# A change to a kernel

A Trainium2 kernel in raw Bass. Each change is traced through the code before it is run; then its result is given, and at the end why.

## The inputs

From the reference program:

~~~python
D_MODEL = 1024
BATCH = 1
SEQ = 512
DEPTH = 1
DEC_BATCH = 8
DEC_SEQ = 8
PAST_LEN = 2048
PAGE_SIZE = 128
D_MIX = D_MODEL
A_HEADS = 4
A_DK = 128
A_DV = 128
A_WIDTH = A_HEADS * A_DV
B_HEADS = 8
B_DH = 64
B_WIDTH = B_HEADS * B_DH
IDX_HEADS = 16
IDX_DIM = 64
TOPK_MAX = 256
ROPE_THETA = 500000.0
B_ROT = B_DH // 4
IDX_ROT = IDX_DIM // 4
HGRN_CHUNK = 64
Q_BLOCK = 128
LN_EPS = 1e-5
ALPHA = (2.0 * DEPTH) ** 0.25
BETA = (8.0 * DEPTH) ** -0.25
IN_WIDTHS = (A_HEADS * A_DK, A_HEADS * A_DK, A_WIDTH, A_WIDTH,
             B_WIDTH, B_WIDTH, B_WIDTH, B_WIDTH,
             IDX_HEADS * IDX_DIM, IDX_DIM, IDX_HEADS)
IN_OFFSETS = tuple(sum(IN_WIDTHS[: i + 1]) for i in range(len(IN_WIDTHS) - 1))
D_IN = sum(IN_WIDTHS)
kernel_name = "hymba_hgrn2_dsa_deepnorm_step"
_drawn_inputs = setup_inputs
def setup_inputs(seed: int = 0) -> dict:
    key = jax.random.key(seed)
    ks = jax.random.split(key, 16)
    n_pages = PAST_LEN // PAGE_SIZE
    n_used = DEC_BATCH * n_pages
    n_pool = (n_used * 5) // 4
    f32 = jnp.float32
    nrm = lambda k, shape, s: s * jax.random.normal(k, shape, f32)
    page_table = jax.random.permutation(ks[0], n_pool)[:n_used].reshape(DEC_BATCH, n_pages).astype(jnp.int32)
    return {
        "x_prompt": nrm(ks[1], (BATCH, SEQ, D_MODEL), 1.0),
        "x_sample": nrm(ks[2], (DEC_BATCH, DEC_SEQ, D_MODEL), 1.0),
        "cache_k": nrm(ks[3], (n_pool, DEPTH, PAGE_SIZE, B_HEADS, B_DH), 1.0),
        "cache_v": nrm(ks[4], (n_pool, DEPTH, PAGE_SIZE, B_HEADS, B_DH), 1.0),
        "cache_kidx": nrm(ks[5], (n_pool, DEPTH, PAGE_SIZE, IDX_DIM), 1.0),
        "state_hgrn": nrm(ks[6], (DEPTH, DEC_BATCH, A_HEADS, A_DK, A_DV), 0.5),
        "page_table": page_table,
        "w_in": nrm(ks[7], (DEPTH, D_MODEL, D_IN), D_MODEL ** -0.5),
        "hgrn_lb_logits": nrm(ks[8], (DEPTH + 1, A_HEADS * A_DK), 0.5),
        "hgrn_norm_g": 1.0 + nrm(ks[9], (DEPTH, A_DV), 0.02),
        "idx_norm_g": 1.0 + nrm(ks[10], (DEPTH, IDX_DIM), 0.02),
        "idx_norm_b": nrm(ks[11], (DEPTH, IDX_DIM), 0.02),
        "w_out": nrm(ks[12], (DEPTH, D_MIX, D_MODEL), BETA * D_MIX ** -0.5),
        "ln_g": 1.0 + nrm(ks[13], (DEPTH, D_MODEL), 0.02),
        "ln_b": nrm(ks[14], (DEPTH, D_MODEL), 0.02),
    }
def setup_inputs(seed=0):
    import zlib
    import numpy as np
    out = dict(_drawn_inputs(seed))
    spreads = {}
    factors = {'cache_k': 3.409,
     'cache_v': 2.709,
     'cache_kidx': 2.885,
     'hgrn_norm_g': 23.886,
     'idx_norm_b': 2.765,
     'ln_g': 7.447,
     'ln_b': 7.844}
    for name, (base, spread) in spreads.items():
        noise = np.random.default_rng([zlib.crc32(name.encode()), seed]).standard_normal(out[name].shape)
        drawn = base * np.exp(spread * noise) if base else spread * noise
        out[name] = __import__('jax').numpy.asarray(drawn.astype(out[name].dtype))
    for name, factor in factors.items():
        out[name] = (out[name] * factor).astype(out[name].dtype)
    return out
~~~

## The kernel

This version passes the check below. Parts that the changes do not touch are left out, as marked.

~~~python
from contextlib import ExitStack
import numpy as np
import concourse.bass as bass
from concourse import mybir
ALU = mybir.AluOpType
ACT = mybir.ActivationFunctionType
F32 = mybir.dt.float32
BF16 = mybir.dt.bfloat16
I32 = mybir.dt.int32
U8 = mybir.dt.uint8
AX = mybir.AxisListType
P = 128
D = 1024
SEQ = 512
NSEQ, NNEW = 8, 8
NS = NSEQ * NNEW
TOK = SEQ + NS
NT = SEQ // P
KC = D // P
HA = 4
HB, DH = 8, 64
HI = 16
PAGE, NPG = 128, 16
PAST = PAGE * NPG
W2 = HB * DH
LS = PAST + NS
# ... lines 27 to 79 left out
class Tally:
    def __init__(self, eng, sem, n=0):
        self.eng, self.sem, self.n = eng, sem, n
    def add(self, ins):
        ins.then_inc(self.sem, 1)
        self.n = self.n + 1
    def wait(self):
        self.eng.wait_ge(self.sem, self.n)
    def link(self, ins):
        self.add(ins)
        self.wait()
def hybrid_step(nc, x_prompt, x_sample, cache_k, cache_v, cache_kidx, state_hgrn, page_table,
# ... lines 92 to 99 left out
    with ExitStack() as ctx:
        def sb(name, shape, dt=F32):
            return ctx.enter_context(nc.sbuf_tensor(name, shape, dt))
        def sem(name):
            return ctx.enter_context(nc.semaphore(name))
        def sems(name, n):
            return [sem(f"{name}{i}") for i in range(n)]
        ident = sb("ident", [P, P])
# ... lines 108 to 121 left out
        qT = late[:, 4 * TOK:8 * TOK].rearrange("p (c n) -> p c n", c=4)
# ... lines 123 to 125 left out
        v_tok = sb("v_tok", [P, NT + 1, W2])
        bias_s = sb("bias_s", [NS, LS], BF16)
# ... lines 128 to 132 left out
        at = [0]
# ... lines 134 to 138 left out
        psum = ctx.enter_context(nc.psum_tensor("banks", [P, 8, 512], F32))
        at[0] = 0
# ... lines 141 to 156 left out
        at[0] = LOADED
# ... lines 158 to 164 left out
        S = carve(LS)[0:NS]
        newbias = carve(NS)[0:NS]
        SP = {b: bias_p[:, POFF[b]:POFF[b] + (b + 1) * P] for b in (1, 2, 3)}
        kiwi_f = relu_s[0][0:80, 0:TOK]
# ... lines 169 to 179 left out
        x_in, x_half = sems("x_in", NT + 1), sems("x_half", 2)
        x_tr, x_ev = sem("x_tr"), sem("x_ev")
        w_got = sems("w_got", 2)
        proj, proj_ev = sem("proj"), sem("proj_ev")
        var_ok, std_ok, kin_ok = sem("var_ok"), sem("std_ok"), sem("kin_ok")
        act_own, dve_own, pool_own = sem("act_own"), sem("dve_own"), sem("pool_own")
        roped = sem("roped")
        wrep_ok = sem("wrep_ok")
# ... lines 188 to 194 stand in the diff
        kw, kw_out = sem("kw"), sem("kw_out")
        wseq_ok, rel, relu_ok, comb, rel_n, relun_ok, comb_n = (sem("wseq_ok"), sem("rel"), sem("relu_ok"), sem("comb"),
# ... lines 197 to 208 left out
        GB_, IA_, GA_ = 6, 7, 8
# ... lines 210 to 218 left out
        EARLY = [(1, NT), (1, QT0), (2, NT), (1, QT0 + 1)]
        LATER = tiles(1, QT0 + 2, NT) + tiles(2, QT0, NT)
        ORDER = EARLY + LATER + tiles(3, 0, NT + 1) + tiles(4, 0, NT + 1) + [(5, NT)] + tiles(5, 0, NT)
# ... lines 222 to 226 left out
        TURNS = [("k", 0), ("k", 1), ("q", NT), ("k", 2), ("k", 3), ("k", NT)] + [("q", t) for t in range(NT)]
        TURN_NO = {x: n for n, x in enumerate(TURNS)}
        TURN_AT = {NT: TURNS[0:1], 0: TURNS[1:2], 1: TURNS[2:4], 2: TURNS[4:5], 3: TURNS[5:6]}
        STORES = 3 * (NT + 1) * 16
        at[0] = 0
# ... lines 232 to 236 left out
        ia, ga = aT[:, :, 0:W2], aT[:, :, W2:D]
        probs = [carve(2 * P) for _ in range(2)]
        pT = [carve(2 * P) for _ in range(2)]
        probs_n, pT_n, acc = carve(P), carve(P), carve(P)
        assert at[0] <= LOADED
        at[0] = LOADED
# ... lines 243 to 246 left out
        at[0] = SCORES
        v_buf = [carve(4 * W2).rearrange("p (g n) -> p g n", n=W2) for _ in range(2)]
        masks = carve(W2).bitcast(BF16)
        mark, marks_t, low = (carve(32) for _ in range(3))
        row_sums = [carve(32) for _ in range(2)]
        qst = arena[:, 23040:23040 + 2 * W2]
        assert qst.shape == q32.shape and SCORES + LS + NS <= 23040
        pick4 = runs[:, 0:256].bitcast(BF16)
        tops = [runs[:, 256 + a * P:256 + (a + 1) * P].rearrange("p (g n) -> p g n", g=4) for a in range(2)]
        sums_t = runs[:, 512:544]
        qbd = ga[:, NT]
        qdiag = [ga[:, 2 + a].rearrange("p (e b q) -> p e b q", e=16, b=4) for a in range(2)]
# ... lines 259 to 263 left out
        qbd_v = qbd.rearrange("p (s j n) -> p s j n", s=NSEQ, j=4)
        spare = wbuf[:, 1].rearrange("p c n -> p (c n)")
        kg = [spare[:, b * 2048:(b + 1) * 2048] for b in range(2)]
        kg_v = [v.rearrange("p (i e c) -> p e i c", i=4, c=32) for v in kg]
        k_in, v_in = sems("k_in", 2), sems("v_in", 2)
# ... lines 269 to 281 stand in the diff
        NG = 4 * NSEQ
        FEATURES = [4, 5, 6, 7, 0, 1, 2, 3]
# ... lines 284 to 286 left out
        assert len(UNITS) == NG
        FILLS = ([(GB_, t) for t in range(NT + 1)] + [("f", i, h) for i in FEATURES[:4] for h in range(2)]
                 + [(IA_, t) for t in range(NT + 1)] + [("f", i, h) for i in FEATURES[4:] for h in range(2)]
                 + [(GA_, t) for t in range(NT + 1)])
# ... lines 291 to 297 left out
        def page_loads(e, cache, buf, arrived, n):
            for i in range(4):
# ... lines 300 to 305 stand in the diff
        at[0] = KEEP2
        xr = [carve(D) for _ in range(2)]
        assert at[0] <= LOADED
        at[0] = LOADED
        fg, pairs, qE = (carve(4 * TOK).rearrange("p (h n) -> p h n", h=HA) for _ in range(3))
# ... lines 311 to 314 left out
        for b in (2, 4):
            n = HA * (TOK // b)
            decay[b] = pairs_flat[:, at_pairs:at_pairs + n].rearrange("p (h n) -> p h n", h=HA)
            at_pairs += n
        for b in [2 ** i for i in range(3, 8) if 2 ** i <= CH]:
            n = HA * ((TOK if b <= NNEW else SEQ) // b)
# ... lines 321 to 397 left out
        ln_in, xr_in = sem("ln_in"), sems("xr_in", 2)
        yb, y_half, zr, zv, zs, zf = sem("yb"), sem("y_half"), sem("zr"), sem("zv"), sem("zs"), sem("zf")
        y_st = sems("y_st", 2)
# ... lines 401 to 409 left out
        with nc.Block() as block:
            @block.sync
            def _(sp):
# ... lines 413 to 421 left out
                for a in range(2):
                    for h in range(HA):
                        sp.dma_start(lbl[:, a, h:h + 1], hgrn_lb_logits[a, h * P:(h + 1) * P].unsqueeze(1)).then_inc(lb_in, 16)
# ... lines 425 to 429 left out
                sp.wait_ge(roped, ROPED_Q[NT])
                for t in range(2):
                    for a in range(4):
# ... lines 433 to 443 stand in the diff
                sp.wait_ge(qk, 5 * NSEQ)
                sp.dma_start(levels_f, c_levels.rearrange("p (l n) -> p l n", l=NLEV)).then_inc(lev_in, 16)
                sp.wait_ge(v_free, NG)
# ... lines 447 to 483 left out
            def pe_project(pe, order, then=None):
                for g, t in order:
# ... lines 486 to 489 left out
                    if n >= PB:
                        pe.wait_ge(proj_ev, n - PB + 1)
# ... lines 492 to 502 left out
            def _(pe):
# ... lines 504 to 531 left out
                def turn_indexer_keys():
                    pe.wait_ge(roped, 1)
# ... lines 534 to 536 left out
                    pe.transpose(psum[0:DH, TB + 1, 0:NS], kin[0:NS, NT, :], ident[0:NS, 0:NS]).then_inc(tr, 1)
                    pe.wait_ge(wrep_ok, 1)
                    pe.matmul(psum[:, CB, 0:NS], w_rep, ident[0:NS, 0:NS], start=True, stop=True).then_inc(tr, 1)
# ... lines 540 to 542 left out
                pe.wait_ge(roped, 2)
# ... lines 544 to 550 left out
                pe.wait_ge(proj_ev, len(EARLY))
# ... lines 552 to 594 left out
                def turn_queries(g, t):
                    if t == QT0:
                        pe.wait_ge(s_ok, 9)
                        pe.wait_ge(roped, ROPED_QI)
# ... lines 599 to 614 left out
                def turn(x, bank):
                    n = TURN_NO[x]
                    src, t = (k_tok, q_tok)[x[0] == "q"], x[1]
                    pe.wait_ge(roped, ROPED_Q[t] if x[0] == "q" else ROPED_QI + t + 1)
                    pe.wait_ge(tr2_act, min(n, 6))
                    for c in range(4):
                        mm = pe.transpose(psum[:, bank, c * P:c * P + ROWS[t]],
                                          src[0:ROWS[t], t, c * P:(c + 1) * P],
                                          ident[0:ROWS[t], 0:ROWS[t]])
                    mm.then_inc(tr2, 1)
                def relevance_and_turns(g, t):
                    turns = TURN_AT[t] if g == 5 else []
                    for x in turns[0:1]:
                        turn(x, RB)
                    prompt_relevance(g, t)
                    for x in turns[1:2]:
                        turn(x, RB)
# ... lines 632 to 635 left out
                def queries(s, j):
                    return qbd[:, s * NS + 16 * j:s * NS + 16 * j + 16]
# ... lines 638 to 645 stand in the diff
                        pe.wait_ge(qdiag_ok, 4 * (s + 1))
                    bank = psum[:, SB0 + n % 2, 0:2 * P]
                    page = masks[:, (4 * (s // 4) + g) * P:(4 * (s // 4) + g + 1) * P]
                    pe.matmul(bank, pick4[:, s % 4 * P:(s % 4 + 1) * P], page.unsqueeze(1).to_broadcast([P, 2, P]),
                              start=True, stop=False, skip_group_check=True)
                    pe.wait_ge(kg_ok, 2 * n + 2)
# ... lines 652 to 659 left out
                def logits_new(s):
                    bank = psum[:, MB, M_S]
                    if s:
                        pe.wait_ge(o_ok, s)
                    pe.matmul(bank, pick[:, s * P:(s + 1) * P], bias_s[:, PAST:LS], start=True, stop=False,
# ... lines 665 to 689 left out
                def turn_probs_new(s):
                    pe.wait_ge(ex, 9 * s + 9)
                    pe.transpose(psum[:, MB, M_P], probs_n, ident[:]).then_inc(p_tr, 1)
# ... lines 693 to 708 left out
                def token_tile(g, t, chunks, bank=FB, free=None):
                    n = FILL_NO[g, t]
                    if chunks[0] == 0:
                        pe.wait_ge(w_got[WB[g]], 16 * WCOUNT[g])
                        pe.wait_ge(fill_ev, n if free is None else free)
                    split = 2 if t == NT else 1
                    for c in chunks:
                        for a in range(split):
                            mm = pe.matmul(psum[a * NS:a * NS + ROWS[t], bank, 0:512 // split],
                                           xT[:, c, t * P:t * P + ROWS[t]],
                                           wbuf[:, WB[g], c, a * 512 // split:(a + 1) * 512 // split],
                                           start=(c == 0), stop=(c == KC - 1), skip_group_check=(split == 2))
                    if chunks[-1] == KC - 1:
                        mm.then_inc(fill, 1)
                def unit(n, part):
                    kind, i, h = UNITS[n]
                    if kind == "f":
                        feature_half(i, h, range(4 * part, 4 * part + 4))
                    elif i == NT:
                        token_tile(kind, i, range(4 * part, 4 * part + 4))
                    else:
                        token_tile(kind, i, range(4 * h + 2 * part, 4 * h + 2 * part + 2))
                everything = range(KC)
# ... lines 732 to 749 stand in the diff
                        turn_probs_new(n // 4 - 1)
                    if not last:
# ... lines 752 to 769 stand in the diff
                        pe.wait_ge(lv_ev, n - 1)
                    if n == 0:
                        pe.wait_ge(fill_ev, FILL_NO[GA_, 1] + 1)
# ... lines 773 to 784 left out
                                           qq[:, h, c0:c0 + CH], start=True, stop=True, skip_group_check=True)
                    mm.then_inc(lv, 1)
# ... lines 787 to 793 stand in the diff
                        pe.wait_ge(lmax, a - 1)
                    r = DH * (h % 2)
                    pe.matmul(psum[:, 3 + a % 2, 0:(b + 1) * P], qT[r:r + DH, h // 2, b * P:(b + 1) * P],
                              kT[r:r + DH, h // 2, 0:(b + 1) * P], start=True, stop=True).then_inc(lg, 1)
                def turn_prompt(a):
# ... lines 799 to 802 left out
                    for k in range(b + 1):
                        mm = pe.transpose(psum[:, 5 + a % 2, k * P:(k + 1) * P], prb[a % 2][:, k * P:(k + 1) * P], ident[:])
                    mm.then_inc(ltr, 1)
                def prompt_values(a):
# ... lines 807 to 810 left out
                    for k in range(b + 1):
                        mm = pe.matmul(psum[:, 7, 0:DH], prT[a % 2][:, k * P:(k + 1) * P],
                                       v_tok[:, k, h * DH:(h + 1) * DH], start=(k == 0), stop=(k == b))
# ... lines 814 to 980 left out
            def turned_out(e, copy, done, x, bank):
                dst, t = (kT, qT)[x[0] == "q"], x[1]
                e.wait_ge(tr2, TURN_NO[x] + 1)
                copy(dst[:, :, t * P:t * P + ROWS[t]],
                     psum[:, bank, :].rearrange("p (c n) -> p c n", c=4)[:, :, 0:ROWS[t]]).then_inc(done, 1)
            def act_evac(act, order, then=None):
                for g, t in order:
# ... lines 988 to 992 left out
                    for a in range(split):
                        o = dest[0:ROWS[t], t, a * w // split:(a + 1) * w // split]
                        i_ = psum[a * NS:a * NS + ROWS[t], n % PB, 0:w // split]
                        if g == 5:
                            ins = nc.scalar.mul(o, i_, DH ** -0.5)
                        else:
                            ins = nc.scalar.copy(o, i_)
                        if split == 2 and a == 0:
                            ins.then_inc(act_own, 1)
# ... lines 1002 to 1004 left out
                    ins.then_inc(proj_ev, 1)
# ... lines 1006 to 1010 left out
            def _(act):
                act.dma_start(ident[:], c_ident).then_inc(pages_in, 16)
# ... lines 1013 to 1019 left out
                for a in range(2):
                    act.wait_ge(kw, a + 1)
                    nc.scalar.copy(kiwi_f[:, a * HALF:(a + 1) * HALF], psum[0:80, a, 0:HALF]).then_inc(kw_out, 1)
                act.wait_ge(kw, 3)
                nc.scalar.copy(kiwi[:, 0:NT, :], psum[:, TB, 0:NT * 80].rearrange("p (t n) -> p t n", n=80)).then_inc(kw_out, 1)
                nc.scalar.copy(kiwi[0:NS, NT, :], psum[0:NS, TB, NT * 80:(NT + 1) * 80]).then_inc(kw_out, 1)
# ... lines 1026 to 1029 left out
                for a in range(2):
                    ins = queries_apart(nc.scalar.copy, 1, a)
                    if a == 0:
                        ins.then_inc(act_own, 1)
                halves_out[0] += 1
                act.wait_ge(act_own, halves_out[0])
                ins.then_inc(qs_act, 1)
                for s in range(NSEQ):
# ... lines 1038 to 1043 left out
                    if s == 5:
                        act.wait_ge(comb, 4)
                        for k in range(4):
                            scores_in_order(nc.scalar.copy, 0, k).then_inc(s_ok, 1)
# ... lines 1048 to 1050 left out
                for k in range(2):
                    scores_in_order(nc.scalar.copy, 1, k).then_inc(s_ok, 1)
                act.wait_ge(comb_n, 1)
                nc.scalar.copy(S[:, PAST:], psum[0:NS, TB + 1, 0:NS]).then_inc(s_ok, 1)
# ... lines 1055 to 1094 left out
                def filled(x, bank=FB):
                    n = FILL_NO[x]
                    act.wait_ge(fill, n + 1)
                    if x[0] == "f":
                        _, i, h = x
                        nc.scalar.copy(aF[:, i, h * HALF:(h + 1) * HALF], psum[:, bank, 0:HALF]).then_inc(fill_ev, 1)
                        return
                    g, t = x
                    dest = {GB_: gB, IA_: ia, GA_: ga}[g]
                    if t < NT:
                        nc.scalar.copy(dest[:, t, :], psum[:, bank, :]).then_inc(fill_ev, 1)
                        return
                    for a in range(2):
                        ins = nc.scalar.copy(dest[0:NS, t, a * 256:(a + 1) * 256], psum[a * NS:a * NS + NS, bank, 0:256])
                        if a == 0:
                            ins.then_inc(act_own, 1)
                    halves_out[0] += 1
# ... lines 1112 to 1119 stand in the diff
                        act.wait_ge(qk, 5 * (s - 1))
                    for b in range(4):
                        r = slice(32 * b, 32 * b + 32)
                        nc.scalar.copy(qdiag[s % 2][r, :, b, :], q32_v[r, s // 4, :, c:c + NNEW]).then_inc(qdiag_ok, 1)
                def exponential(n):
# ... lines 1125 to 1128 left out
                    for u in range(2):
                        nc.scalar.activation(probs[n % 2][:, u * P:(u + 1) * P],
# ... lines 1131 to 1143 stand in the diff
                    act.wait_ge(p_tr, 5 * s + 5)
                    if s:
                        act.wait_ge(pv, s)
                    nc.scalar.copy(pT_n, psum[:, MB, M_P]).then_inc(p_ev, 1)
                def exponential_new(s):
# ... lines 1149 to 1156 stand in the diff
                    nc.scalar.activation(cexp[s % 2], nmx[s % 2], ACT.Exp, bias=nmax[s % 2], scale=-1.0).then_inc(c_ok, 1)
# ... lines 1158 to 1164 stand in the diff
                def fill_out(n):
                    kind, i, h = UNITS[n]
                    if kind == "f":
                        filled((kind, i, h))
                        m = FEATURES.index(i)
                        if h == 1 and m + 2 < len(FEATURES):
                            load_wf(m + 2)
                    elif h == 1 or i == NT:
                        filled((kind, i))
                def weight_pieces(g, pieces):
                    c0, w = GROUPS[g]
# ... lines 1176 to 1194 stand in the diff
                        weight_pieces(UNITS[k][0] + 1, range(2 * (n + 1 - k), min(2 * (n + 1 - k) + 2, KC)))
                    if n % 4 == 2 and 4 < n < NG - 2:
                        queries_apart_by_group(n // 4 + 1)
                act.wait_ge(kg_ok, 2 * NG)
# ... lines 1199 to 1201 left out
                filled((GA_, 0), 0)
# ... lines 1203 to 1205 left out
                filled((GA_, 1), 1)
# ... lines 1207 to 1215 left out
                def probs_out(a):
                    act.wait_ge(ltr, a + 1)
                    if a >= 2:
                        act.wait_ge(lpv, a - 1)
                    w = (JOB_BLOCK(a) + 1) * P
                    nc.scalar.copy(prT[a % 2][:, 0:w], psum[:, 5 + a % 2, 0:w]).then_inc(ltr_ev, 1)
                def keys_back(t):
                    act.wait_ge(turned, t + 1)
                    nc.scalar.copy(kdT[0:ROWS[t], t, :], psum[0:ROWS[t], t % 2, :]).then_inc(turned_ev, 1)
# ... lines 1225 to 1236 left out
                nc.scalar.activation(ga[:, 0:NT], ga[:, 0:NT], ACT.Silu).then_inc(gate_ok, 1)
                nc.scalar.activation(ga[0:NS, NT], ga[0:NS, NT], ACT.Silu).then_inc(gate_ok, 1)
# ... lines 1239 to 1256 left out
                def deviation(t):
                    if t == NT:
                        act.wait_ge(yb, 2 * NT + 1)
                        act.wait_ge(y_st[t % 2], 16 * (t // 2))
                        nc.scalar.copy(z[t % 2][0:NS, 512:D], psum[NS:2 * NS, YB + (2 * t) % 4, :]).then_inc(y_half, 1)
# ... lines 1262 to 1286 left out
            def _(dve):
# ... lines 1288 to 1302 left out
                me.wait()
                for t in range(NT + 1):
                    me.add(nc.vector.bn_aggr(mv[0:ROWS[t], t, :], stats[0:ROWS[t], t, :]))
                me.wait()
# ... lines 1307 to 1319 left out
                for a, op in ((0, ALU.mult), (1, ALU.add)):
                    ins = nc.vector.tensor_tensor(kin, kin, gki[:, a, :].unsqueeze(1).to_broadcast([P, NT + 1, DH]), op)
                    if a == 0:
                        me.link(ins)
                ins.then_inc(kin_ok, 1)
                dve.wait_ge(const_in, NCONST)
                me.link(nc.vector.tensor_copy(pick[:], pick_f))
                def both(cols, view):
                    for h in range(2):
                        ins = nc.vector.tensor_copy(cols(h), view)
                        if h == 0:
                            me.add(ins)
                    ins.then_inc(tr_ev, 1)
# ... lines 1333 to 1340 left out
                for s in range(NSEQ):
                    at_s = s % 4 * NNEW
                    nc.vector.tensor_copy(w_seq[:, s, at_s:at_s + NNEW],
                                          w_all[:, s * NNEW:(s + 1) * NNEW]).then_inc(wseq_ok, 1)
# ... lines 1345 to 1348 left out
                me.wait()
# ... lines 1350 to 1361 left out
                nc.vector.tensor_tensor(S[:, PAST:], S[:, PAST:], own[:, 1, :], ALU.add).then_inc(topk, 1)
                dve.wait_ge(lb_in, 2 * HA * 16)
                me.link(nc.vector.tensor_tensor(lb, lbl[:, 0], lbl[:, 1], ALU.max))
                nc.vector.tensor_tensor(lbt, lbl, lb.unsqueeze(1).to_broadcast([P, 2, HA]), ALU.subtract).then_inc(lb_ok, 1)
# ... lines 1366 to 1377 left out
                nc.vector.tensor_tensor(bias_s[:, PAST:], newbias, own[:, 2, :], ALU.add).then_inc(bias_ok, 1)
                def turn_keys(n):
                    dve.wait_ge(k_in[n % 2], 64 * (n // 2) + 64)
                    if n >= 2:
                        dve.wait_ge(qk, q_no(n - 2) + 1)
                    for a in range(2):
                        w = slice(1024 * a, 1024 * a + 1024)
                        nc.vector.transpose(kg[n % 2][:, w], k_buf[n % 2].rearrange("p g n -> p (g n)")[:, w]).then_inc(kg_ok, 1)
# ... lines 1386 to 1388 left out
                def negmax(n):
# ... lines 1390 to 1397 left out
                    nc.vector.transpose(tops[s % 2][:, g], low).then_inc(mx, 1)
# ... lines 1399 to 1401 left out
                def negmax_new(s):
                    dve.wait_ge(qk, 5 * s + 5)
                    nc.vector.tensor_reduce(nmx[s % 2][:, 4:5], psum[:, MB, M_S], AX.X, ALU.max, negate=True).then_inc(mx, 1)
# ... lines 1405 to 1409 left out
                def shares(s):
# ... lines 1411 to 1420 left out
                    me.link(nc.vector.reciprocal(rtotal[a], total[a]))
                    me.add(nc.vector.tensor_scalar(cexp[a], cexp[a], rtotal[a], None, ALU.mult))
                def gather_out(s):
                    share = cexp[s % 2]
                    me.wait()
                    dve.wait_ge(v_free, 4 * s + 4)
                    dve.wait_ge(pv, s + 1)
                    me.link(nc.vector.tensor_scalar(acc, psum[:, OB, 0:P], share[:, 0:1], None, ALU.mult))
                    for g in (1, 2, 3):
                        me.link(nc.vector.scalar_tensor_tensor(acc, psum[:, OB, g * P:(g + 1) * P], share[:, g:g + 1],
                                                               acc, ALU.mult, ALU.add))
                    nc.vector.scalar_tensor_tensor(osb[:, s, :], psum[:, MB, M_O], share[:, 4:5],
                                                   acc, ALU.mult, ALU.add).then_inc(o_ok, 1)
                def lower_bound():
                    dve.wait_ge(lb_ok, 2)
                    me.link(nc.vector.tensor_tensor(lbc, lbt[:, 0], lbt[:, 1], ALU.add))
                    me.link(nc.vector.reciprocal(lbc, lbc))
                    me.link(nc.vector.tensor_tensor(lb, lbt[:, 0], lbc, ALU.mult))
                    me.link(nc.vector.tensor_scalar(lbc, lb, -1.0, 1.0, ALU.mult, ALU.add))
# ... lines 1440 to 1460 stand in the diff
                    if k == 0:
                        dve.wait_ge(sp_ok, 3)
                    dve.wait_ge(topk, base + max(k - 2, 0))
                    if step % 2 == 0:
                        nc.vector.max(best[:, b, :], SP[b]).then_inc(topk, 1)
# ... lines 1466 to 1495 stand in the diff
                        gather_out(s - 1)
                    if g == 0 and s:
                        shares(s - 1)
                    if more:
# ... lines 1500 to 1505 stand in the diff
                def prompt_bias():
                    dve.wait_ge(topk, base + 3 * NG)
# ... lines 1508 to 1510 left out
                    me.wait()
# ... lines 1512 to 1514 left out
                    me.wait()
# ... lines 1516 to 1519 left out
                def input_key():
                    dve.wait_ge(sig_ok, 2)
                    for h in range(HA):
                        ins = nc.vector.tensor_scalar(ky[:, h], ky[:, h], lbc[:, h:h + 1], None, ALU.mult)
                    ins.then_inc(key_ok, 1)
                def masks_in():
# ... lines 1526 to 1528 left out
                    me.wait()
# ... lines 1530 to 1534 left out
                def longer_runs(l):
# ... lines 1536 to 1539 left out
                    nc.vector.tensor_tensor(decay[2 * LEVELS[l]][:, :, 0:n].unsqueeze(3), left, right, ALU.mult).then_inc(run_ok, 1)
                def decay_by(l, c):
# ... lines 1542 to 1548 left out
                    nc.vector.tensor_tensor(queries, queries, left.to_broadcast(list(queries.shape)), ALU.mult).then_inc(qe_ok, 1)
                    nc.vector.tensor_tensor(keys, keys, right.to_broadcast(list(keys.shape)), ALU.mult).then_inc(ke_ok, 1)
# ... lines 1551 to 1612 left out
                def outputs(t):
                    if t < NT:
                        for a in range(2):
                            r = slice(a * CH, (a + 1) * CH)
                            dve.wait_ge(oc, 2 * t + a if t else 1)
                            ins = nc.vector.tensor_copy(oa[r, t, :], psum[r, (2, 6)[a] + t % 2, :])
                            if a == 0:
                                me.add(ins)
                        me.wait()
                        ins.then_inc(oc_ev, 1)
                        return
                    dve.wait_ge(dec_o, HA // 2)
                    for a in range(2):
                        ins = nc.vector.tensor_copy(oa[0:NS, t, :].rearrange("p (g a n) -> p a g n", g=2, a=2)[:, a],
# ... lines 1627 to 1629 left out
                    me.wait()
                    ins.then_inc(oc_ev, 1)
# ... lines 1632 to 1635 left out
                def norm_and_gate(t):
# ... lines 1637 to 1641 left out
                    for h in range(HA):
                        o = oa[0:r, t, h * P:(h + 1) * P]
                        ins = nc.vector.scalar_tensor_tensor(o, o, v[:, h:h + 1], ga[0:r, t, h * P:(h + 1) * P],
                                                             ALU.mult, ALU.mult)
                    ins.then_inc(mixed, 1)
                def new_decode_state(h):
                    dve.wait_ge(skv, h + 1)
                    dve.wait_ge(sdec, h + 1)
                    for a in range(2):
                        v = s0[:, 4 * a:4 * a + 4, h, :]
                        ins = nc.vector.tensor_tensor(v, v, psum[:, 4 * (h % 2) + a, :].rearrange("p (s n) -> p s n", s=4),
                                                      ALU.add)
                    ins.then_inc(skv_ev, 1)
                def decode_gate(a):
                    dve.wait_ge(turned_ev, 2 * (NT + 1))
                    dve.wait_ge(os_tr, a + 1)
                    for h in range(2):
# ... lines 1659 to 1662 left out
                        ins = nc.vector.tensor_tensor(g, src, g, ALU.mult)
                        if h == 0:
                            me.add(ins)
                    ins.then_inc(os_ev, 1)
# ... lines 1667 to 1683 left out
                def add_and_norm(t):
# ... lines 1685 to 1705 left out
                    me.wait()
# ... lines 1707 to 1722 left out
            def _(pool):
# ... lines 1724 to 1737 left out
                def rotate(view, r, t, heads):
# ... lines 1739 to 1747 left out
                    me.wait()
                    me.add(nc.gpsimd.tensor_tensor(x1, tmp[0], tmp[1], ALU.subtract))
                    me.wait()
                    nc.gpsimd.tensor_tensor(x2, tmp[2], tmp[3], ALU.add).then_inc(roped, 1)
# ... lines 1752 to 1758 left out
                for t in [NT] + list(range(QT0, NT)):
                    r = ROWS[t]
                    pool.wait_ge(proj_ev, SLOT[2, t] + 1)
                    pool.wait_ge(roped, n)
# ... lines 1763 to 1767 left out
                def weigh(g, t):
                    for m in indexer_jobs(g, t):
# ... lines 1770 to 1777 left out
                        if h == HI - 1:
                            d = SP[b][:, b * P:]
                            pool.wait_ge(pacc, m + 1)
# ... lines 1781 to 1786 stand in the diff
                        pool.wait_ge(proj_ev, SLOT[g, t] + 1)
                        if g in (4, 5):
                            pool.wait_ge(roped, n)
# ... lines 1790 to 1793 left out
                    if out_p is not None:
                        pool.wait_ge(roped, n)
                        for t in range(NT):
                            store(out_p[0, t, 0].rearrange("p h d -> p (h d)"), view[:, t, :])
                        store(out_s[:, 0].rearrange("s t h d -> (s t) (h d)"), view[0:NS, NT, :])
                assert NSTORE[0] == STORES
# ... lines 1800 to 1806 stand in the diff
                    if m >= 2:
                        pool.wait_ge(v_free, m - 1)
# ... lines 1809 to 1811 left out
                pool.wait_ge(v_free, NG)
# ... lines 1813 to 1816 left out
                for h in range(HA):
                    if h == 2:
                        pool.wait_ge(lmax, NA)
                    nc.gpsimd.tensor_tensor(qx[h], seqcols.rearrange("p (s n) -> p s n", s=NSEQ),
                                            qE[:, h, SEQ:TOK].unsqueeze(1).to_broadcast([P, NSEQ, NS]),
# ... lines 1822 to 1824 left out
                for t in range(NT + 1):
                    r = ROWS[t]
                    v = ga[0:r, t].rearrange("p (h n) -> p h n", h=HA)
                    nc.gpsimd.tensor_tensor(v, v, gn[0:r].unsqueeze(1).to_broadcast([r, HA, P]), ALU.mult).then_inc(gate_ok, 1)
                def values_apart(h):
                    nc.gpsimd.tensor_tensor(vx[h], ia[0:NS, NT, h * P:(h + 1) * P].unsqueeze(1).to_broadcast([NS, NSEQ, P]),
                                            ofseq[:].unsqueeze(2).to_broadcast([NS, NSEQ, P]), ALU.mult).then_inc(vx_ok, 1)
# ... lines 1832 to 1864 left out
~~~

## The check

Each version is built for the chip and then run in the instruction-level simulator with its race detector on. The run must end, and the outputs must be finite and agree with the reference within bounds. A version can fail by a data race, a semaphore race, a deadlock, NaN or inf, wrong values, a read of memory that it has not written, or a refusal by the build. The simulator fills memory that was never written with NaN and refuses most reads of bytes that still belong to an earlier tile.

## Change 1, to the kernel above

~~~diff
--- before.py
+++ after.py
@@ -188,7 +188,7 @@
         tr, tr_ev = sem("tr"), sem("tr_ev")
         qi_tr, qi_tr_ev = sem("qi_tr"), sem("qi_tr_ev")
         qs_tr, qs_dve, qs_act = sem("qs_tr"), sem("qs_dve"), sem("qs_act")
-        tr2, tr2_act, tr2_dve = sem("tr2"), sem("tr2_act"), sem("tr2_dve")
+        tr2, tr2_act = sem("tr2"), sem("tr2_act")
         bias_ok, sp_ok = sem("bias_ok"), sem("sp_ok")
         kidx_in, kidx_tr, kidx_ev = sems("kidx_in", NSEQ), sem("kidx_tr"), sem("kidx_ev")
         table_in, rows_ok, wk_in = sem("table_in"), sem("rows_ok"), sem("wk_in")
@@ -269,13 +269,14 @@
         v_free = sem("v_free")
         wf_in, fill, fill_ev = sems("wf_in", 2), sem("fill"), sem("fill_ev")
         sig_ok = sem("sig_ok")
-        kg_ok, new_in, masks_got, q_zero = sem("kg_ok"), sem("new_in"), sem("masks_got"), sem("q_zero")
+        kg_ok, new_in, masks_got, q_zero = sem("kg_ok"), sem("new_in"), sems("masks_got", 2), sem("q_zero")
         turned_new, diag_ok, qdiag_ok = sem("turned_new"), sem("diag_ok"), sem("qdiag_ok")
         qk, mx, ex = sem("qk"), sem("mx"), sem("ex")
         p_tr, p_ev, pv = sem("p_tr"), sem("p_ev"), sem("pv")
         nm_ok, c_ok, o_ok = sem("nm_ok"), sem("c_ok"), sem("o_ok")
         qbd_ok, banks_ok = sem("qbd_ok"), sem("banks_ok")
         FB, SB0, PTB, OB, MB = 0, 3, 5, 6, 7
+        QB = (1, 2, 4, 5)
         M_S, M_O, M_P = slice(64, 128), slice(128, 256), slice(256, 384)
         NPAGES = cache_k.shape[0]
         HALF = TOK // 2
@@ -300,6 +301,11 @@
                 pg = e.value_load(pages[0:1, 4 * n + i:4 * n + i + 1], min_val=0, max_val=NPAGES - 1)
                 e.dma_start(buf[n % 2][:, i, :],
                             cache[bass.ds(pg, 1), 0].rearrange("a p h d -> p (a h d)")).then_inc(arrived[n % 2], 16)
+        def load_masks(e, a, groups):
+            for b in groups:
+                e.dma_start(masks[32 * b:32 * b + 32, a * W2:(a + 1) * W2].rearrange("p (g n) -> p g n", g=4),
+                            bias_s[32 * a:32 * a + 32, 0:PAST].rearrange("p (g b n) -> p b g n", g=4, b=4)[:, b]
+                            ).then_inc(masks_got[a], 16)
         def hold(dve, value):
             dve.wait_ge(topk, value)
             nc.vector.memset(small[:, 95:96], 0.0)
@@ -433,11 +439,8 @@
                         sp.dma_start(qst[32 * a:32 * a + 32, t * W2:(t + 1) * W2],
                                      q_tok[32 * t:32 * t + 32, NT, :]).then_inc(new_in, 16)
                 sp.wait_ge(bias_ok, 1)
-                for a in range(2):
-                    for b in range(4):
-                        sp.dma_start(masks[32 * b:32 * b + 32, a * W2:(a + 1) * W2].rearrange("p (g n) -> p g n", g=4),
-                                     bias_s[32 * a:32 * a + 32, 0:PAST].rearrange("p (g b n) -> p b g n", g=4, b=4)[:, b]
-                                     ).then_inc(masks_got, 16)
+                load_masks(sp, 0, range(2))
+                load_masks(sp, 1, range(4))
                 for n in range(2, NG):
                     sp.wait_ge(kg_ok, 2 * (n - 1))
                     page_loads(sp, cache_k, k_buf, k_in, n)
@@ -638,8 +641,9 @@
                 def logits(n):
                     s, g = n // 4, n % 4
                     if n == 0:
-                        pe.wait_ge(masks_got, 8 * 16)
                         pe.wait_ge(diag_ok, 1)
+                    if n % 16 == 0:
+                        pe.wait_ge(masks_got[n // 16], 4 * 16)
                     if n >= 2:
                         pe.wait_ge(ex, ex_no(n - 2))
                     if g == 0:
@@ -732,18 +736,17 @@
                 pe.wait_ge(proj_ev, max(n for n in range(len(ORDER)) if n % PB == FB) + 1)
                 token_tile(GB_, 0, everything)
                 pe.wait_ge(prelu, 3 * HI)
+                pe.wait_ge(proj_ev, len(ORDER))
                 for t in range(NT):
-                    turn(("q", t), SB0 + 1 + t)
-                pe.wait_ge(proj_ev, len(ORDER))
+                    turn(("q", t), QB[t])
                 pe.wait_ge(bias_ok, 1)
                 for n in range(NG + 1):
                     last = n == NG
                     if n == 0:
-                        for m in range(2):
-                            unit(m, 0)
-                            unit(m, 1)
+                        unit(0, 0)
+                        unit(0, 1)
                         pe.wait_ge(qbd_ok, 2)
-                        pe.wait_ge(tr2_act, 8)
+                        pe.wait_ge(tr2_act, len(TURNS))
                     if n:
                         turn_probs(n - 1)
                     if n and n % 4 == 0:
@@ -752,18 +755,20 @@
                         logits(n)
                         if n % 4 == 3:
                             logits_new(n // 4)
-                    if n == NG - 1:
+                    if n == NG:
+                        token_tile(GA_, 1, everything, 1, 0)
+                    elif n == NG - 1:
                         token_tile(GA_, 0, everything)
-                    elif 0 < n < NG - 1:
+                    else:
                         unit(n + 1, 0)
                         unit(n + 1, 1)
                     if n == 1:
-                        pe.wait_ge(banks_ok, 4)
+                        pe.wait_ge(banks_ok, 2)
+                        pe.wait_ge(q_zero, 1)
                     if n:
                         values(n - 1)
                     if n and n % 4 == 0:
                         values_new(n // 4 - 1)
-                token_tile(GA_, 1, everything, 1, 0)
                 def level_job(n):
                     l, c = JOBS[n]
                     if n >= 2:
@@ -787,7 +792,7 @@
                 def prompt_logits(a):
                     h, b = JOB_HEAD(a), JOB_BLOCK(a)
                     if a == 0:
-                        pe.wait_ge(tr2_dve, 2)
+                        pe.wait_ge(tr2_act, len(TURNS))
                         pe.wait_ge(ex, 9 * NSEQ)
                         pe.wait_ge(o_ok, NSEQ)
                     if a >= 2:
@@ -1112,8 +1117,17 @@
                     act.wait_ge(act_own, halves_out[0])
                     ins.then_inc(fill_ev, 1)
                 filled((GB_, 0))
-                for t in range(2):
-                    turned_out(act, nc.scalar.copy, tr2_act, ("q", t), SB0 + 1 + t)
+                for t in range(NT):
+                    turned_out(act, nc.scalar.copy, tr2_act, ("q", t), QB[t])
+                def sample_queries():
+                    act.wait_ge(q_zero, 1)
+                    nc.scalar.copy(psum[:, OB, :], ga[:, 2]).then_inc(banks_ok, 1)
+                    nc.scalar.copy(psum[:, MB, :], ga[:, 2]).then_inc(banks_ok, 1)
+                    act.wait_ge(tr2_act, TURN_NO["q", NT] + 1)
+                    for h in range(2):
+                        nc.scalar.copy(qbd_v[DH * h:DH * h + DH, :, :, NNEW * h:NNEW * h + NNEW],
+                                       qT[DH * h:DH * h + DH, :, SEQ:TOK].rearrange("p j (s q) -> p s j q", s=NSEQ)
+                                       ).then_inc(qbd_ok, 1)
                 def queries_apart_by_group(s):
                     c = s % 4 * NNEW
                     if s >= 2:
@@ -1131,13 +1145,13 @@
                                              psum[:, SB0 + n % 2, u * P:(u + 1) * P],
                                              ACT.Exp, bias=tops[s % 2][:, g, u:u + 1],
                                              accum_out=row_sums[s % 2][:, 2 * g + u:2 * g + u + 1]).then_inc(ex, 1)
-                def probs_out(n, groups):
+                def probs_out(n):
                     act.wait_ge(p_tr, q_no(n) + 1)
                     if n >= 2:
                         act.wait_ge(v_free, n - 1)
                     turned_p = psum[:, PTB, 0:2 * P].rearrange("p (u c b q) -> p b c u q", u=2, c=4, b=4)
                     by_page = pT[n % 2].rearrange("p (c i u q) -> p i c u q", c=4, i=4, u=2)
-                    for i in groups:
+                    for i in range(4):
                         for b in range(4):
                             nc.scalar.copy(by_page[32 * b:32 * b + 32, i], turned_p[32 * i:32 * i + 32, b]).then_inc(p_ev, 1)
                 def probs_new_out(s):
@@ -1149,8 +1163,6 @@
                     act.wait_ge(mx, 5 * s + 5)
                     if s:
                         act.wait_ge(p_tr, 5 * s)
-                    else:
-                        act.wait_ge(banks_ok, 4)
                     nc.scalar.activation(probs_n[:, 0:NS], psum[:, MB, M_S], ACT.Exp, bias=nmx[s % 2][:, 4:5],
                                          accum_out=sums[s % 2][:, 4:5]).then_inc(ex, 1)
                     act.wait_ge(nm_ok, s + 1)
@@ -1158,7 +1170,10 @@
                 act.wait_ge(pacc, 3 * HI)
                 act.wait_ge(stored, STORES)
                 act.wait_ge(tr2, len(TURNS))
-                act.wait_ge(q_zero, 1)
+                sample_queries()
+                act.wait_ge(banks_ok, 2)
+                act.wait_ge(bias_ok, 1)
+                load_masks(act, 0, range(2, 4))
                 act.wait_ge(turned_new, 1)
                 queries_apart_by_group(0)
                 queries_apart_by_group(1)
@@ -1176,19 +1191,16 @@
                     for c in pieces:
                         act.dma_start(wbuf[:, WB[g], c, 0:w], w_rows[:, c, c0:c0 + w]).then_inc(w_got[WB[g]], 16)
                 fill_out(0)
-                fill_out(1)
                 for n in range(NG + 1):
                     if n:
-                        probs_out(n - 1, range(2))
+                        probs_out(n - 1)
                     if n < NG:
                         exponential(n)
                     if n % 4 == 3:
                         exponential_new(n // 4)
-                    if n:
-                        probs_out(n - 1, range(2, 4))
                     if n and n % 4 == 0:
                         probs_new_out(n // 4 - 1)
-                    if 0 < n < NG - 1:
+                    if n < NG - 1:
                         fill_out(n + 1)
                     last_tile = [k for k in range(NG) if UNITS[k][0] in (GB_, IA_) and UNITS[k][1] == NT and k <= n + 1][-1:]
                     for k in last_tile:
@@ -1440,21 +1452,6 @@
                 def new_queries():
                     dve.wait_ge(new_in, 8 * 16)
                     nc.vector.transpose(q32, qst).then_inc(turned_new, 1)
-                def decode_queries():
-                    me.link(nc.vector.memset(qbd, 0.0))
-                    dve.wait_ge(tr2_act, TURN_NO["q", NT] + 1)
-                    for h in range(2):
-                        nc.vector.tensor_copy(
-                            qbd_v[DH * h:DH * h + DH, :, :, NNEW * h:NNEW * h + NNEW],
-                            qT[DH * h:DH * h + DH, :, SEQ:TOK].rearrange("p j (s q) -> p s j q", s=NSEQ)).then_inc(qbd_ok, 1)
-                def rest_of_queries():
-                    for t in (2, 3):
-                        turned_out(dve, nc.vector.tensor_copy, tr2_dve, ("q", t), SB0 + 1 + t)
-                    dve.wait_ge(tr2_dve, 2)
-                    nc.vector.memset(psum[:, OB, :], 0.0).then_inc(banks_ok, 1)
-                    nc.vector.memset(psum[:, MB, :], 0.0).then_inc(banks_ok, 1)
-                    nc.vector.memset(probs_n, 0.0).then_inc(banks_ok, 1)
-                    nc.vector.memset(v_tok[NS:P, NT, :], 0.0).then_inc(banks_ok, 1)
                 base = 2 * (TOPK_S // 8) + 1
                 def strike(k):
                     b, step = k % 3 + 1, k // 3
@@ -1466,30 +1463,19 @@
                     else:
                         nc.vector.match_replace(SP[b], best[:, b, :], SP[b], TAKEN).then_inc(topk, 1)
                 new_queries()
+                dve.wait_ge(diag_ok, 1)
                 dve.wait_ge(pacc, 3 * HI)
-                for a in range(4):
-                    ins = nc.vector.tensor_copy(pick4[:, a * P:(a + 1) * P].rearrange("p (c i q) -> p c i q", c=4, i=4),
-                                                ident[:].rearrange("p (i s q) -> p s i q", i=4, s=4)[:, a].unsqueeze(1)
-                                                .to_broadcast([P, 4, 4, NNEW]))
-                    if a < 3:
-                        me.add(ins)
-                me.wait()
-                ins.then_inc(diag_ok, 1)
-                me.add(nc.vector.memset(mark, 0.0))
-                me.add(nc.vector.memset(row_sums[0], 0.0))
-                me.add(nc.vector.memset(row_sums[1], 0.0))
-                me.wait()
                 dve.wait_ge(roped, ROPED_Q[NT - 1])
                 dve.wait_ge(stored, STORES)
                 for n in range(NG + 1):
                     s, g = n // 4, n % 4
                     more = n < NG
-                    if more:
+                    if n == 0:
+                        turn_keys(0)
+                        turn_keys(1)
+                    elif 1 < n < NG:
                         turn_keys(n)
-                    if n == 0:
-                        decode_queries()
-                        rest_of_queries()
-                    if more:
+                    if 0 < n < NG:
                         strike(3 * n)
                         strike(3 * n + 1)
                     if g == 1 and s > 0:
@@ -1500,6 +1486,9 @@
                         negmax(n)
                         if g == 3:
                             negmax_new(s)
+                        if n == 0:
+                            strike(0)
+                            strike(1)
                         strike(3 * n + 2)
                     if n == NG // 2:
                         lower_bound()
@@ -1781,6 +1770,16 @@
                             me.link(nc.gpsimd.tensor_tensor(d, d, tri[:, 0, :], ALU.mult))
                             nc.gpsimd.tensor_tensor(d, d, tri[:, 1, :], ALU.add).then_inc(sp_ok, 1)
                 pool.wait_ge(const_in, NCONST)
+                me.wait()
+                me.link(nc.gpsimd.memset(v_tok[NS:P, NT, :], 0.0))
+                for v in (mark, row_sums[0], row_sums[1]):
+                    me.add(nc.gpsimd.memset(v, 0.0))
+                for a in range(4):
+                    me.add(nc.gpsimd.tensor_copy(pick4[:, a * P:(a + 1) * P].rearrange("p (c i q) -> p c i q", c=4, i=4),
+                                                 ident[:].rearrange("p (i s q) -> p s i q", i=4, s=4)[:, a].unsqueeze(1)
+                                                 .to_broadcast([P, 4, 4, NNEW])))
+                me.wait()
+                nc.gpsimd.memset(low, 0.0).then_inc(diag_ok, 1)
                 for g, view in ((3, v_tok), (4, k_tok), (5, q_tok)):
                     for t in [x[1] for x in ORDER if x[0] == g]:
                         r = ROWS[t]
@@ -1800,7 +1799,9 @@
                 pool.wait_ge(ofseq_in, 16)
                 pool.wait_ge(gn_in, 16)
                 pool.wait_ge(pacc, 3 * HI)
-                me.link(nc.gpsimd.memset(ga[:, 2], 0.0))
+                for v in (ga[:, 2], probs_n, qbd):
+                    me.add(nc.gpsimd.memset(v, 0.0))
+                me.wait()
                 nc.gpsimd.memset(ga[:, 3], 0.0).then_inc(q_zero, 1)
                 pool.wait_ge(bias_ok, 1)
                 for m in range(NG):
~~~

### Trace

1. Hunks in order.
- a. `tr2_dve` is removed.
- b. `masks_got` becomes two semaphores; `QB = (1, 2, 4, 5)` names the PSUM banks of the prompt-query transposes.
- c. `load_masks(e, a, groups)`: DMA `bias_s` to `masks`, +16 on `masks_got[a]`.
- d. SP issues a=0, b=0,1 and a=1, b=0..3.
- e. PE `logits` waits `masks_got[n // 16]` >= 64 at n=0, 16.
- f. PE: `proj_ev` wait moves before the turns; banks `QB[t]`; `unit(1)` moves behind `logits(0)` in trip 0; `tr2_act` wait becomes 10; `banks_ok` 2 and `q_zero` 1 at n=1; `token_tile(GA_, 1)` into bank 1 moves before `values(31)`.
- g. `prompt_logits` waits `tr2_act` >= 10.
- h. ACT evacuates all four turns; `sample_queries` copies `ga[:, 2]` to banks OB=6, MB=7 and `qT` to `qbd`.
- i. `probs_out` does all four groups; the `banks_ok` wait leaves `exponential_new`.
- j. ACT calls `sample_queries`, waits `banks_ok` 2 and `bias_ok`, issues a=0, b=2,3; `fill_out(1)` moves into trip 0.
- k. DVE loses `decode_queries`, `rest_of_queries`, the `pick4` build and memsets; waits `diag_ok`; reorders `turn_keys`, `strike`.
- l. Pool zeroes `v_tok[NS:P, NT]`, `mark`, `row_sums`, `low`, builds `pick4`, raises `diag_ok`; later zeroes `probs_n`, `qbd` before `q_zero`.

2. Masks. `masks_got[0]` gets 2×16 from SP and 2×16 from ACT, total 64; `masks_got[1]` gets 4×16 = 64. Both waits are the full totals, so no partial count is relied on. `logits` reads column block `4 * (s // 4) + g`: blocks 0..3 (a=0) for n<16, blocks 4..7 (a=1) from n=16. ACT's loads follow `act.wait_ge(bias_ok, 1)`. Each semaphore matches the half it guards. `masks_got[0]` is now fed from two HWDGE queues; the Trainium skill, "DMA: Bandwidth & Descriptors", asks for waits on multiples of 16, and the wait here is for the full total.

3. `tr2_act`. Ten TURNS; ACT formerly gave 8, now 10, one per turn. `turn` waits `min(n, 6)` = 6 for n=6..9. PE raises `tr2` to 7..10, ACT waits `tr2` >= n+1 and copies. ACT's `filled((GB_, 0))` needs `fill` 1, issued by PE before the turns. No cycle forms, and the wait for 10 is reachable.

4. Banks 1, 2, 4, 5 instead of 4, 5, 6, 7. Banks 1 and 2 may be projection banks (`n % PB`); `pe.wait_ge(proj_ev, len(ORDER))` now stands before the turns and closes that. Banks 4, 5 were used here already. Later writers of banks 4 (`logits(1)`), 5 (`turn_probs`) and 1 (GA_,1) follow PE's `tr2_act` >= 10. `token_tile(GA_, 1, everything, 1, 0)` writes only bank 1 and reads `xT` and `wbuf`; `fill` order stays GA_0 then GA_1.

5. ACT writes to banks 6 and 7: who used them last? Earlier PE users (TB, CB, RB are in left-out lines) precede the turns on PE, and `act.wait_ge(tr2, len(TURNS))` covers them, since matmuls complete in order. Pool cannot read PSUM. Any earlier DVE read lies in left-out lines. The copies are fp32, 512 wide, a legal ScalarE PSUM write. Source `ga[:, 2]` is zeroed by Pool, `me.wait()` precedes the `q_zero` increment, and ACT waits `q_zero` 1. `qdiag[0]` = `ga[:, 2]` is overwritten by `queries_apart_by_group(0)` only after `act.wait_ge(banks_ok, 2)`, which closes the write-after-read.

6. Is bank 7 zeroed before `logits_new(0)` at n=3? PE waits `banks_ok` 2 at n=1. `exponential_new(0)` follows ACT's own `banks_ok` wait and `mx` 5. The removed wait also guarded `probs_n`; ACT's `q_zero` wait now does. PE's read of `probs_n` follows `q_zero` at n=1 and `ex`.

7. `qbd` = `ga[:, NT]`. Pool zeroes it before `q_zero`; ACT fills it after `q_zero` and after `tr2_act` >= 3, which covers the `qT` sample columns. `qbd_ok` reaches 2; PE waits 2 at n=0. `ga` lies below LOADED, in bytes that held earlier data. The DVE memset stood behind `pacc`, `roped` and `stored`; the Pool memset stands behind `pacc` 48, Pool's own `roped` waits, and whatever precedes line 1800. No `stored` wait is printed on Pool before it. The stores read `kin`, `v_tok`, `k_tok`; `v_tok` is its own tensor, and the placement of the other two is left out. `probs_n` has the same gap. This stays open.

8. Pool's early block. `mark`, `low`, `row_sums` are carved after `v_buf` (2×2048) and `masks` (512): offset SCORES+4608 onward, 160 floats. `S` plus `newbias` span 2112+64 = 2176 floats from SCORES, so these do not overlap them. `qst` sits at 23040, at or above SCORES+2176; overlap with SCORES+4608..4768 depends on SCORES, which is not printed. The block runs after `const_in` and after Pool's qi rotation loop (`proj_ev` for group 2), much earlier than before. The earlier DVE version waited `pacc` >= 48 first, which suggests these bytes or `runs` (holding `pick4`) alias buffers of the indexer phase. The owners of `runs` and of the carves between LOADED and SCORES are left out; the printed lines neither show nor exclude an overlap.

9. `v_tok[NS:P, NT, :]` memset on Pool: start partition 64, 64 partitions, SBUF, legal. ACT's evacuation writes `[0:NS]` of that tile, disjoint. The store reads `view[0:NS, NT, :]`. PE reads it after `diag_ok` at `logits(0)`. `pick4` copy: fp32 `ident` to bf16, four-dimensional pattern, SBUF both sides, allowed on GpSimd. `ident` arrives on `pages_in`; whether Pool waits for it directly is not printed. Pool has waited `proj_ev`, whose projections consume `xT` made by PE transposes with `ident`, so the load precedes it transitively.

10. DVE keys. n=0: `turn_keys(0)`, `turn_keys(1)`, `kg_ok` 4; n=1 none; n=2: waits `qk` q_no(0)+1; n=31 last, total 64 = `2 * NG`. `k_in[1]` >= 64 needs page load 1, which SP's loop from n=2 assumes was issued earlier. SP's `kg_ok` >= 2(n−1) still maps to `turn_keys(n-2)`. Strikes keep the order 0, 1, 2, 3…; strike 0 and 1 now follow `negmax(0)`. `strike(0)` waits `sp_ok` 3, which Pool raises in `weigh` without needing decode progress.

11. Fill cycle. PE trip 0: `unit(0)` waits `fill_ev`, then `qbd_ok`, `logits(0)` (needs `diag_ok`, masks, `qdiag_ok` 4, `kg_ok` 2), then `unit(1)`. ACT: `sample_queries`, masks, `queries_apart_by_group(0)`, `(1)`, then `fill_out(0)`, `exponential(0)` (needs `mx` from `negmax(0)`, after `logits(0)`), `fill_out(1)`. Each ACT wait is fed by PE work issued earlier. Trip 30: `unit(31)`, `fill_out(31)`; trip 31: GA_0. Counts match.

12. `probs_out(n-1)` whole before `exponential(n)`: waits `p_tr`, from `turn_probs(n-1)` at the head of PE's trip n, and `v_free` n−2, from `values(n-3)`, already issued. `p_ev` still gains 16 per call in the same order, and `probs_new_out` follows it as before.

13. Weighing. No count, bank or wait in the printed lines fails. The riskiest new accesses are Pool's early writes of `pick4`, `mark`, `row_sums`, `low`, and its memsets of `qbd` and `probs_n` without a printed `stored` wait; readers are closed by `diag_ok` and `q_zero`, while earlier owners of those bytes are left out. The bank writes close on `act.wait_ge(banks_ok, 2)`. The forecast is a pass, with a data race on aliased arena bytes as the main alternative.

Verdict before the run: it passes the check (chance of passing: 56 in 100).

### Result

The version failed with a data race.

~~~text
RaceCondition: Serialization hazard (Pool instruction with Q7 core 4 writing SBUF partitions 64-79 then Pool instruction with Q7 core 0 writing SBUF partitions 64-79): the earlier instruction is Pool instruction #55 and engine Pool is only synchronized with Pool instructions through #54 when the current instruction issues; two Q7 cores both reading, or both writing, the same 16 SBUF partitions at the same time can corrupt data and hang the Pool engine (seen on trn2 hardware). Make the Pool engine wait for the earlier instruction's completion before it issues the current one.
Earlier instruction:
I-9078 :  PL TensorTensor wait:S[pool_own]>=25 out=[dt.float32@arena_set+3080:[[25600, 128], [64, 16], [1, 8]]] in=[dt.float32@arena_set+12944:[[25600, 128], [1, 128]], dt.float32@arena_set+13072:[[25600, 128], [1, 128]]] op=AluOpType.add  update:S[roped]++1
Current instruction:
I-9086 :  PL Memset wait:S[pool_own]>=25 out=[dt.float32@v_tok_set+165888:[[2560, 64], [1, 512]]] mode=Const constant=0  update:S[pool_own]++1
~~~

## Trying a fix

The hazard is between two Pool instructions. The earlier one, #55, adds `tmp[2]` and `tmp[3]` into `x2` at the end of `rotate`, over 128 partitions, so core 4 writes 64-79. It raises `roped`, not `pool_own`. The change's `me.link(nc.gpsimd.memset(v_tok[NS:P, NT, :], 0.0))` starts at partition 64; cores are counted from that start, so core 0 writes 64-79. Its only printed Pool ordering is `me.wait()`, here `pool_own` >= 25, which omits #55. Step 9 called the start legal without counting cores. A repair can wait for the last indexer rotation. `turn` expects key tile t at `ROPED_QI + t + 1`, so `ROPED_QI` is the count before the key rotations. Waiting before the memset keeps its placement. The later added Pool writes start at partition 0, and the memset's `link` orders the next one.

~~~diff
--- before.py
+++ after.py
@@ -1772,4 +1772,5 @@
                 pool.wait_ge(const_in, NCONST)
                 me.wait()
+                pool.wait_ge(roped, ROPED_QI)
                 me.link(nc.gpsimd.memset(v_tok[NS:P, NT, :], 0.0))
                 for v in (mark, row_sums[0], row_sums[1]):
~~~

The new wait covers instruction #55, and the memset's own link covers what follows it. Its count is already due from Pool's earlier rotations, so no deadlock is expected. No counter or buffer changes. The remaining risk is a fault hidden by the first: `runs` or the carves holding `mark` and `low` may share bytes with the indexer phase, and `probs_n` and `qbd` are zeroed without a printed `stored` wait. Those owners are left out, so a pass is only moderately likely. Chance of passing: 66 in 100.

The patched version passed the check.

The run confirms that a wait on `roped` before the memset ends the reported hazard; it was not run on a chip. The patch cures the fault and keeps the change. It gives up only the overlap of the memset with the last indexer rotation. The definition of `ROPED_QI` is left out; the try infers its value from the printed waits in `turn`.

## Why change 1 failed

The rule comes from the message: two Q7 cores must not both write, or both read, the same 16 partitions at once; no shared byte is needed. The Trainium skill, "GPSIMD Engine Reference", says consecutive Pool instructions are no barrier between cores. Before the change this memset ran on VectorE, so no Q7 core took part in it. The message reports corruption and hangs seen on trn2; no chip run is shown.

The trace in hindsight. Step 9 closed the memset on bytes alone: "start partition 64, 64 partitions, SBUF, legal. ACT's evacuation writes `[0:NS]` of that tile, disjoint." It never looked at the previous Pool instruction. Step 8 even noted "The block runs after `const_in` and after Pool's qi rotation loop", and no step asked what the new `me.wait()` covers. Step 13's "No count, bank or wait in the printed lines fails" is therefore false, and the alternative it names, a race on aliased arena bytes, is a different fault from the one reported.

The printed code shows it. `Tally.wait` counts only what goes through `add`, and `rotate` ends on `.then_inc(roped, 1)`, outside the tally. The neighbouring Pool loops use `pool.wait_ge(roped, n)`, and the `me.link` around this memset fences only its far side.

Step 9's remark that `xT` is "made by PE transposes with `ident`" rests on unprinted lines. Step 11's "Each ACT wait is fed by PE work issued earlier" is too wide: ACT also waits for `q_zero`, which Pool raises, and for `turned_new`, which VectorE raises. Neither wait is the fault. The counts in steps 2, 3 and 10 hold. The aliasing doubts of steps 7 and 8 concern lines that the patched version keeps unchanged; its check reported no race there, which settles nothing about the chip.

To carry over. When an instruction is moved onto GpSimd, compare its start partition with those of the Pool instructions that may still be running beside it, before and after. Where different starts give the same 16 partitions to different cores, and both instructions write them or both read them, the later one needs a wait or an explicit drain that covers the earlier one's completion, the wait on the semaphore and up to the count that it raises or on something ordered after it. Disjoint bytes do not remove the hazard.
